# A change to a kernel

A Trainium2 kernel in raw Bass. Each change is traced through the code before it is run; then its result is given, and at the end why.

## The inputs

From the reference program:

~~~python
D_MODEL = 1024
BATCH = 1
SEQ = 1024
DEPTH = 1
DEC_BATCH = 8
DEC_SEQ = 8
PAST_LEN = 8192
PAGE_SIZE = 128
D_MIX = D_MODEL
D_RG = D_MIX // 2
D_SG = D_MIX - D_RG
RG_HEADS = 8
RG_HEAD_DIM = D_RG // RG_HEADS
SG_HEADS = 8
SG_HEAD_DIM = D_SG // SG_HEADS
CHUNK = 128
CONV_W = 4
LRU_C = 8.0
D_FF = 4 * D_MODEL
D_IN = 2 * D_RG + 2 * D_SG
EPS = 1e-6
kernel_name = 'hymba_rglru_gmlp_decoder_step'
_drawn_inputs = setup_inputs
def setup_inputs(seed: int = 0) -> dict:
    key = jax.random.key(seed)
    ks = jax.random.split(key, 32)
    f32 = jnp.float32
    def nrm(k, shape, scale):
        return jax.random.normal(k, shape, f32) * scale
    p_lru = jax.random.uniform(ks[12], (DEPTH, D_RG), f32, 0.9, 0.999)
    return {
        'x_prompt': nrm(ks[0], (BATCH, SEQ, D_MODEL), 1.0),
        'x_sample': nrm(ks[1], (DEC_BATCH, DEC_SEQ, D_MODEL), 1.0),
        'c_prompt': nrm(ks[2], (BATCH, D_MODEL), 1.0),
        'c_sample': nrm(ks[3], (DEC_BATCH, D_MODEL), 1.0),
        'state_conv': nrm(ks[4], (DEPTH, DEC_BATCH, CONV_W - 1, D_RG), 1.0),
        'state_rglru': nrm(ks[5], (DEPTH, DEC_BATCH, D_RG), 0.5),
        'w_ada': nrm(ks[6], (DEPTH, D_MODEL, 6 * D_MODEL), 0.5 * D_MODEL ** -0.5),
        'b_ada': nrm(ks[7], (DEPTH, 6 * D_MODEL), 0.1),
        'g_mix': 1.0 + nrm(ks[8], (DEPTH, D_MODEL), 0.1),
        'g_ffn': 1.0 + nrm(ks[9], (DEPTH, D_MODEL), 0.1),
        'w_in': nrm(ks[10], (DEPTH, D_MODEL, D_IN), D_MODEL ** -0.5),
        'conv_w': nrm(ks[11], (DEPTH, CONV_W, D_RG), CONV_W ** -0.5),
        'conv_b': nrm(ks[13], (DEPTH, D_RG), 0.02),
        'w_ra': nrm(ks[14], (DEPTH, RG_HEADS, RG_HEAD_DIM, RG_HEAD_DIM), RG_HEAD_DIM ** -0.5),
        'b_ra': nrm(ks[15], (DEPTH, RG_HEADS, RG_HEAD_DIM), 0.02),
        'w_ri': nrm(ks[16], (DEPTH, RG_HEADS, RG_HEAD_DIM, RG_HEAD_DIM), RG_HEAD_DIM ** -0.5),
        'b_ri': nrm(ks[17], (DEPTH, RG_HEADS, RG_HEAD_DIM), 0.02),
        'lru_l': jnp.log(p_lru) - jnp.log1p(-p_lru),
        'ln_v_g': 1.0 + nrm(ks[18], (DEPTH, D_SG), 0.1),
        'ln_v_b': nrm(ks[19], (DEPTH, D_SG), 0.02),
        'w_s': nrm(ks[20], (DEPTH, SG_HEADS, CHUNK, CHUNK), 0.5 * CHUNK ** -0.5),
        'b_s': 1.0 + nrm(ks[21], (DEPTH, SG_HEADS, CHUNK), 0.1),
        'g_rg': 1.0 + nrm(ks[22], (DEPTH, D_RG), 0.1),
        'g_sg': 1.0 + nrm(ks[23], (DEPTH, D_SG), 0.1),
        'w_out': nrm(ks[24], (DEPTH, D_MIX, D_MODEL), D_MIX ** -0.5),
        'w_ff1': nrm(ks[25], (DEPTH, D_MODEL, D_FF), D_MODEL ** -0.5),
        'w_ff2': nrm(ks[26], (DEPTH, D_FF, D_MODEL), D_FF ** -0.5),
        'g_final': 1.0 + nrm(ks[27], (D_MODEL,), 0.1),
    }
def setup_inputs(seed=0):
    import zlib
    import numpy as np
    out = dict(_drawn_inputs(seed))
    spreads = {}
    factors = {'b_ra': 8.0, 'b_ri': 8.0, 'ln_v_g': 7.918, 'ln_v_b': 8.0}
    for name, (base, spread) in spreads.items():
        noise = np.random.default_rng([zlib.crc32(name.encode()), seed]).standard_normal(out[name].shape)
        drawn = base * np.exp(spread * noise) if base else spread * noise
        out[name] = __import__('jax').numpy.asarray(drawn.astype(out[name].dtype))
    for name, factor in factors.items():
        out[name] = (out[name] * factor).astype(out[name].dtype)
    return out
~~~

## The kernel

This version passes the check below. Parts that the changes do not touch are left out, as marked.

~~~python
from contextlib import ExitStack
import concourse.bass as bass
from concourse import mybir
F32 = mybir.dt.float32
F32R = mybir.dt.float32r
ALU = mybir.AluOpType
ACT = mybir.ActivationFunctionType
P = 128
D = 1024
T_PROMPT = 1024
NB, TB = 8, 8
T_SAMPLE = NB * TB
T = T_PROMPT + T_SAMPLE
KD = D // P
# ... lines 15 to 21 left out
CHUNK = 128
# ... lines 23 to 25 left out
NC = 1 + NB
N_ADA = 6 * KD
ADA_EARLY = 2 * KD
GROUPS = [(0, 384), (384, 384), (768, 320)]
# ... lines 30 to 37 left out
V_GMIX, V_GFFN, V_GFIN, N_VECS = N_ADA, N_ADA + KD, N_ADA + 2 * KD, N_ADA + 3 * KD
TAILS = HALO + NB * HALO + 1 + NB
PIECE = 512
E_PIECES, L_PIECES = ADA_EARLY * P // PIECE, (N_ADA - ADA_EARLY) * P // PIECE
E_UNITS, L_UNITS = E_PIECES * KD // 2, L_PIECES * KD
# ... lines 43 to 69 left out
def plan_banks():
    turns, use = [0] * 8, {}
    def take(name, bank):
        use[name] = (bank, turns[bank])
        turns[bank] += 1
    take("cond", 6)
    for t in range(NT):
        for h in range(2):
            take(("x", t, h), (2 * t + h) % 6)
    for g, b in enumerate((7, 0, 1)):
        take(("bcx", g), b)
    for p in range(E_PIECES):
        take(("ap_early", p), 2 + p)
    take("vecs", 6)
    take("ada1", 6)
    def slot(i):
        if i in FIRST_SLOT:
            p = FIRST_SLOT.index(i)
            if p > 0:
                take(("turned", p - 1), 7)
            take(("ap", p), 6)
        if i == LAST_TURN:
            take(("turned", L_PIECES - 1), 7)
# ... lines 93 to 160 left out
    for q, bank in zip(range(12, 18), (2, 3, 4, 5, 6, 0)):
        take(("y", *Y_HALVES[q]), bank)
    return use, ff
USE, FF_TURN = plan_banks()
# ... lines 165 to 174 left out
def build(nc, a, out):
    with ExitStack() as ctx:
        sem = lambda name: ctx.enter_context(nc.semaphore(name))
        psum = [ctx.enter_context(nc.psum_tensor(f"bank{b}", [P, 512], F32)) for b in range(8)]
# ... lines 179 to 216 left out
        ada_e = at("ada_e", [ADA_EARLY, NC], tmp(3) + 2560)
        gain_m = at("gain_m", [KD, NC], tmp(3) + 3136)
# ... lines 219 to 253 left out
        vecs = const("vecs", [N_VECS])
        bada = vecs[:, 0:N_ADA]
# ... lines 256 to 316 left out
        piece_turned = sem("piece_turned")
        lam_exp = sem("lam_exp")
        lam_step = sem("lam_step")
        ada_ready = sem("ada_ready")
# ... lines 321 to 376 left out
        def claim(pe, name):
            bank, turn = USE[name]
            if turn > 0:
                pe.wait_ge(free[bank], turn)
            return psum[bank]
        def when_full(eng, name):
            bank, turn = USE[name]
            eng.wait_ge(full[bank], turn + 1)
            return psum[bank]
        def when_read(eng, name):
            bank, turn = USE[name]
            eng.wait_ge(free[bank], turn + 1)
# ... lines 389 to 391 left out
        def wait_ada_lo_read(eng, m):
            if m % KD == KD - 1:
                when_full(eng, ("ap", m // KD))
# ... lines 395 to 401 left out
        full_of = lambda name: full[USE[name][0]]
        free_of = lambda name: free[USE[name][0]]
# ... lines 404 to 414 left out
        def sum_x1_squares(eng, e, i):
# ... lines 416 to 421 left out
            e.tensor_tensor(cols(ss_x, g), cols(ss_x, g), sq_g[:, i % 2, 0:GROUPS[g][1]], ALU.add).then_inc(x1sum, 1)
# ... lines 423 to 426 left out
        def add_y(eng, e, n):
# ... lines 428 to 433 left out
            e.tensor_tensor(cols(ss_x, g), cols(ss_x, g), sq_g[:, n % 2, 0:GROUPS[g][1]], ALU.add).then_inc(ysum, 1)
        block = ctx.enter_context(nc.Block())
        @block.sync
        def _(sp):
            for t in range(NT):
                src = x_p[P * t:P * t + P] if t < NT - 1 else x_s
                sp.dma_start(xin[0:tile_rows(t), t, :], src).then_inc(x_in[t], 16)
            def unit(s, half, src, shape_k):
                if not (isinstance(half, int) and half == 0):
                    sp.wait_ge(lo_done[s], half)
                sp.dma_start(w_raw[:, s, :].rearrange("p (k n) -> p k n", k=shape_k), src).then_inc(raw_in[s], 16)
            def in_unit(n):
                if n == 2:
                    wait_lo(sp, 0)
                elif n > 2:
                    wait_lo(sp, n - 1)
                sp.dma_start(w_raw[:, raw_slot(n), :].rearrange("p (k n) -> p k n", k=KD),
                             w_in_v[:, :, unit_cols[n]:unit_cols[n] + P]).then_inc(raw_in[n % 2], 16)
            def late_unit(m):
                if m < 4:
                    when_full(sp, "ada1")
                else:
                    wait_ada_lo_read(sp, m - 4)
                c = ADA_EARLY * P + PIECE * (m // KD)
                sp.dma_start(ada_ring[:, m % 4, :], w_ada_v[:, m % KD, c:c + PIECE]).then_inc(ada_in[m % 4], 16)
            for u in range(E_UNITS):
                if u == E_UNITS - 2:
                    in_unit(0)
                k, c = u % (KD // 2) * 2, u // (KD // 2) * PIECE
                sp.dma_start(ada_w[:, u, :].rearrange("p (k n) -> p k n", k=2), w_ada_v[:, k:k + 2, c:c + PIECE]
# ... lines 464 to 469 left out
            for n in range(U_OUT, U_FF):
                o = (n - U_OUT) % KD
                if n == U_OUT:
                    wait_lo(sp, n - 1)
                if n == U_OUT + 1:
                    when_full(sp, ("ap", L_PIECES - 1))
# ... lines 476 to 483 left out
            with sp.Fori(0, FF_BLOCKS - 1) as b:
# ... lines 485 to 488 left out
            for t in [t for g in LAST_GROUPS for t in TILES_OF[g]]:
                when_read(sp, ("y", t, 0))
                when_read(sp, ("y", t, 1))
                dst = yp[P * t:P * t + P] if t < NT - 1 else ys
                sp.dma_start(dst, yout[0:tile_rows(t), t, :]).then_inc(stored, 16)
            sp.wait_ge(stored, 16 * NT)
            sp.wait_ge(tails_stored, 64)
        @block.gpsimd
        def _(pool):
# ... lines 498 to 537 left out
                g.tensor_tensor(ada_w_lo[:, u, :], ada_w[:, u, :], f32(early_hi(u)), ALU.subtract
                                ).then_inc(ada_lo_pool, 1)
            pool.wait_ge(hi_done[0], 1)
            g.tensor_tensor(w_lo[:, 0, :], w_raw[:, 0, :], f32(w_hi[:, 0, :]), ALU.subtract).then_inc(lo_done[0], 1)
            def late_lo(i):
                for m in slot_units(i):
# ... lines 544 to 550 stand in the diff
            for q, (m, op) in enumerate(((gain_m, ALU.mult), (ada_e[:, 0:KD], ALU.add))):
                if q > 0:
                    pool.wait_ge(hms_step, q)
                g.tensor_tensor(view, view, m[:, :, 1:NC].unsqueeze(3).to_broadcast([P, KD, NB, TB]), op
                                ).then_inc(hms_step, 1)
            pool.wait_ge(hms_hi, 1)
# ... lines 557 to 560 left out
            for j in range(JB):
                if j == 0:
                    when_read(pool, "rows512")
                    when_read(pool, "rowsum")
# ... lines 565 to 573 left out
                when_read(pool, ("xr", j, 2))
# ... lines 575 to 579 left out
                when_read(pool, ("gi", j, 2))
                g.tensor_tensor(ig[:, 0:SCAN_W], ig[:, 0:SCAN_W], xc[:, 0:SCAN_W], ALU.mult).then_inc(ix_done, 1)
                if j == 2:
                    when_read(pool, ("vt", NT - 1))
# ... lines 584 to 592 left out
            when_read(pool, ("mix", JB - 1, 2))
# ... lines 594 to 606 left out
            for i in range(KD, 3 * KD):
                sum_x1_squares(pool, g, i)
                if i == KD + 5:
                    when_read(pool, "tails")
                    n1, n2 = HALO, HALO + NB * HALO
                    pool.dma_start(out[2][0, 0], tails_out[0:n1, :]).then_inc(tails_stored, 16)
# ... lines 613 to 619 stand in the diff
                g.tensor_tensor(view, view, m[:, :, 1:NC].unsqueeze(3).to_broadcast([P, KD, NB, TB]), op
                                ).then_inc(hfs_step, 1)
            pool.wait_ge(hfs_hi, 1)
            g.tensor_tensor(act_lo[:, :, T_PROMPT:T], smp1[:], f32(act_hi[:, :, T_PROMPT:T]), ALU.subtract
                            ).then_inc(hfs_ready, 1)
# ... lines 625 to 648 left out
        def _(pe):
# ... lines 650 to 652 left out
            def turn_cond():
                pe.wait_ge(cond_in, 32)
                bank = claim(pe, "cond")
                for k in range(KD):
                    last = turn(bank[:, NC * k:NC * k + NC], cond_rows[0:NC, P * k:P * k + P], NC)
                last.then_inc(full_of("cond"), 1)
            pe.wait_ge(pool_set, 7)
            for t in range(NT):
# ... lines 661 to 664 left out
                for h in range(2):
                    bank = claim(pe, ("x", t, h))
# ... lines 667 to 669 left out
                    last.then_inc(full_of(("x", t, h)), 1)
            def spread_scale(name, scale, tiles):
                pe.wait_ge(rstd_done, SCALE_NO[scale])
                bank = claim(pe, name)
                for i, t in enumerate(tiles):
                    r = tile_rows(t)
                    last = turn(bank[:, P * i:P * i + r], rstd[0:r, t:t + 1].to_broadcast([r, P]), r)
                last.then_inc(full_of(name), 1)
            def sum_squares(name, squares, tiles):
                bank = claim(pe, name)
# ... lines 680 to 682 left out
                last.then_inc(full_of(name), 1)
            def small_rows():
                pe.wait_ge(rows512_in, 16 * N_ROW_LOADS)
                bank = claim(pe, "rows512")
                for j in range(JB):
                    last = turn(bank[:, R512 * j:R512 * j + R512], rows512[0:R512, P * j:P * j + P], R512)
                last.then_inc(full_of("rows512"), 1)
            def mixing_weights(half):
                pe.wait_ge(pool_set, 10)
                bank = claim(pe, f"ws{half}")
                for h in range(4):
                    last = turn(bank[:, CHUNK * h:CHUNK * h + CHUNK], ws_raw[:, 4 * half + h, :])
                last.then_inc(full_of(f"ws{half}"), 1)
            def mixing_corner():
                when_read(pe, "ws0")
                when_read(pe, "ws1")
                pe.wait_ge(eye_ready, 2)
                bank = claim(pe, "wsmall")
                mm(bank[0:64, 0:64], eye8[0:TB].rearrange("p b s -> p (b s)"), wsT[0:TB, :, 0:TB],
                   start=True, stop=True).then_inc(full_of("wsmall"), 1)
            def mixing_row_sums():
                bank = claim(pe, "rowsum")
# ... lines 705 to 708 left out
                last.then_inc(full_of("rowsum"), 1)
            def turn_piece(bank, c0):
                for i in range(PIECE // P):
                    last = mm(bank[:, NC * (c0 + i):NC * (c0 + i) + NC], pieces[PB:PE_ROWS, P * i:P * i + P],
                              sel[PB:PE_ROWS, :], start=True, stop=True)
                return last
# ... lines 715 to 717 left out
            turn(claim(pe, "vecs")[:, 0:N_VECS], vec_rows[0:N_VECS, :], N_VECS).then_inc(full_of("vecs"), 1)
            pe.wait_ge(silu_ready, 1)
            pe.wait_ge(eye_ready, 2)
            for u in range(E_UNITS):
                p, q = u // (KD // 2), u % (KD // 2)
                if q == 0:
                    bank = claim(pe, ("ap_early", p))
                pe.wait_ge(ada_lo_dve if u in DVE_UNITS else ada_lo_pool,
                           DVE_UNITS.index(u) + 1 if u in DVE_UNITS else POOL_UNITS.index(u) + 1)
                for part in range(2):
                    src = early_hi(u) if part == 0 else ada_w_lo[:, u, :]
                    for k in range(2):
                        last = mm(bank[0:2 * NC, 0:PIECE], silu2[:, 2 * q + k, :], src[:, PIECE * k:PIECE * k + PIECE],
                                  start=(q == 0 and part == 0 and k == 0), stop=(q == KD // 2 - 1 and part == 1 and k == 1))
                    if part == 0:
                        last.then_inc(ada_hi_read, 1)
                if q == KD // 2 - 1:
                    last.then_inc(full_of(("ap_early", p)), 1)
                if q == KD // 2 - 2 and p > 0:
                    when_read(pe, ("ap_early", p - 1))
                    if p == 1:
                        ada1_bank = claim(pe, "ada1")
                    turn_piece(ada1_bank, PIECE // P * (p - 1)).then_inc(piece_turned, 1)
            when_read(pe, ("ap_early", E_PIECES - 1))
            turn_piece(ada1_bank, PIECE // P * (E_PIECES - 1)).then_inc(full_of("ada1"), 1)
            def split_product(bank, n, w, rhs, k, first, final):
                mm(bank[:, 0:n], w(w_hi), rhs(act_hi if rhs_act[0] else h_hi), start=first, stop=False)
                mm(bank[:, 0:n], w(w_hi), rhs(act_lo if rhs_act[0] else h_lo), start=False, stop=False)
                return mm(bank[:, 0:n], w(w_lo), rhs(act_hi if rhs_act[0] else h_hi), start=False, stop=final)
            rhs_act = [True]
            def project(bank, s, g, wait_k=None):
                c, n = GROUPS[g]
                for k in range(KD):
# ... lines 751 to 756 left out
            def slot():
                i = slots[0]
                slots[0] += 1
                if i in FIRST_SLOT and i > FIRST_SLOT[0] or i == LAST_TURN:
                    p = FIRST_SLOT.index(i) - 1 if i in FIRST_SLOT else L_PIECES - 1
                    when_read(pe, ("ap", p))
                    turn_piece(claim(pe, ("turned", p)), 0).then_inc(full_of(("turned", p)), 1)
                if i in FIRST_SLOT:
                    claim(pe, ("ap", PIECE_OF[i]))
                for m in slot_units(i):
                    p, k = m // KD, m % KD
                    bank = psum[USE["ap", p][0]]
                    pe.wait_ge(ada_lo_pool, len(POOL_UNITS) + m + 1)
                    mm(bank[0:2 * NC, 0:PIECE], silu2[:, k, :], ada_hi[:, m % 2, :], start=(k == 0), stop=False
                       ).then_inc(ada_hi_read, 1)
                    mm(bank[0:2 * NC, 0:PIECE], silu2[:, k, :], ada_lo[:, m % 4, :], start=False, stop=(k == KD - 1)
                       ).then_inc(full_of(("ap", p)) if k == KD - 1 else ada_lo_read, 1)
# ... lines 774 to 781 left out
            def v_by_token(t):
                bank = claim(pe, ("vt", t))
# ... lines 784 to 786 left out
                last.then_inc(full_of(("vt", t)), 1)
            def in_tile(name, j, n, after=()):
                pe.wait_ge(lo_done[n % 2], n // 2 + 1)
                for g in range(3):
                    bank = claim(pe, (name, j, g))
                    project(bank, n % 2, g).then_inc(full_of((name, j, g)), 1)
                    for f in after[g:g + 1]:
                        f()
            for g in range(3):
                for j in range(2):
# ... lines 797 to 803 left out
                    project(claim(pe, ("v", j, g)), j, g, wait_k).then_inc(full_of(("v", j, g)), 1)
# ... lines 805 to 807 left out
            for j in range(JB):
# ... lines 809 to 814 left out
                if j == 0:
                    for jj in range(2, JB):
                        for g in range(3):
                            when_read(pe, ("v", jj, g))
                in_tile("xr", j, U_RG + 2 * j, [lambda g=g: after_group(g, False) for g in range(3)])
                in_tile("yg", j, U_RG + 2 * j + 1, [lambda g=g: after_group(g, True) for g in range(3)])
                if j == JB - 1:
                    pe.wait_ge(v_norm, NT + 2)
                    for jj in range(JB):
                        for g in range(2):
                            bank = claim(pe, ("mix", jj, g))
# ... lines 826 to 830 left out
                            last.then_inc(full_of(("mix", jj, g)), 1)
                        bank = claim(pe, ("mix", jj, 2))
# ... lines 833 to 837 left out
                        last.then_inc(full_of(("mix", jj, 2)), 1)
# ... lines 839 to 841 left out
                for i, name in enumerate(("gr", "gi")):
                    for g, (c, n) in enumerate(SCAN_GROUPS):
                        bank = claim(pe, (name, j, g))
                        mm(bank[:, 0:n], gate_w[:, i, j, :], xc[:, c:c + n],
                           start=True, stop=True).then_inc(full_of((name, j, g)), 1)
# ... lines 847 to 853 left out
            for j, g in SG_ORDER[3 * (JB - 2):]:
                if g == 0:
                    wait_lo(pe, U_U + j)
                project(claim(pe, ("u", j, g)), (U_U + j) % 2, g).then_inc(full_of(("u", j, g)), 1)
# ... lines 858 to 863 left out
            def out_group(n, o, g):
# ... lines 865 to 873 left out
                project(bank, n % 2, g, wait_k if o == 0 else None).then_inc(full_of(("out", o, g)), 1)
            def turn_tails():
# ... lines 876 to 879 left out
                last.then_inc(full_of("tails"), 1)
# ... lines 881 to 900 left out
            def hidden(b, first=False):
                rhs_act[0] = True
                for c, g in FIRST_ORDER if first else HIDDEN_ORDER:
# ... lines 904 to 911 left out
                    project(psum[3 * c + g], c, g, wait_k).then_inc(full[3 * c + g], 1)
# ... lines 913 to 942 left out
            def turn_y(q):
                t, h = Y_HALVES[q]
                r = tile_rows(t)
                bank = claim(pe, ("y", t, h))
                for i in range(4):
                    last = turn(bank[0:r, P * i:P * i + P], xg[:, 4 * h + i, P * t:P * t + r])
                last.then_inc(full_of(("y", t, h)), 1)
            last_b = FF_BLOCKS - 1
            rhs_act[0] = False
            for n, (g, o) in enumerate(LAST_ORDER):
# ... lines 953 to 960 left out
                for k in range(2):
                    last = split_product(psum[bank], width, lambda t: t[:, h, 512 * k + P * i:512 * k + P * i + P],
# ... lines 963 to 977 left out
        def _(act):
            s = nc.scalar
            act.dma_start(cond_rows[0:1, :], a["c_prompt"]).then_inc(cond_in, 16)
            act.dma_start(cond_rows[1:NC, :], a["c_sample"]).then_inc(cond_in, 16)
            loads = [(0, N_ADA, a["b_ada"][0]), (V_GMIX, KD, a["g_mix"][0]), (V_GFFN, KD, a["g_ffn"][0]),
# ... lines 983 to 986 left out
            for t in range(NT):
# ... lines 988 to 992 left out
                if t == 4:
                    bank = when_full(act, "cond")
                    s.activation(silu[:], bank[:, 0:KD * NC].rearrange("p (k c) -> p k c", k=KD), ACT.Sigmoid
                                 ).then_inc(silu_step, 1)
                if t == 6:
                    when_read(act, "cond")
                    s.activation(silu2[:, :, 0:NC], silu[:], ACT.Copy).then_inc(silu_step, 1)
            def root(name, scale, tiles, d):
                bank = when_full(act, name)
# ... lines 1002 to 1004 left out
                for i, (r, t0, t1) in enumerate(parts):
                    ins = s.activation(std[0:r, t0:t1], bank[0:r, t0:t1], ACT.Sqrt, bias=eps[0:r, :], scale=1.0 / d)
                ins.then_inc(free_of(name), 1)
            def split_hi(slot, half, src_read, raw=None):
                act.wait_ge(raw_in[slot], 16 * (half + 1))
                if src_read is not None:
                    act.wait_ge(*src_read)
                s.activation(w_hi[:, slot, :], w_raw[:, slot if raw is None else raw, :], ACT.Copy
                             ).then_inc(hi_done[slot], 1)
            def full_at(name):
                bank, turn = USE[name]
                return full[bank], turn + 1
            act.wait_ge(x_sq, NT)
            act.wait_ge(pool_set, 5)
            for r, t0, t1 in by_rows(range(NT)):
                ins = s.activation(std[0:r, t0:t1], ssq[0:r, t0:t1], ACT.Sqrt, bias=eps[0:r, :], scale=1.0 / D)
            ins.then_inc(std_done, 1)
            def piece_out(name, read):
                bank = when_full(act, name)
                if read is not None:
                    act.wait_ge(*read)
                s.activation(pieces[PB:PE_ROWS, :], bank[0:2 * NC, 0:PIECE], ACT.Copy).then_inc(free_of(name), 1)
            for u in range(E_UNITS):
                if u == E_UNITS - 2:
                    split_hi(0, 0, None)
                act.wait_ge(ada_w_in[u], 16)
                if u >= 4:
                    act.wait_ge(ada_hi_read, u - 3)
                s.activation(early_hi(u), ada_w[:, u, :], ACT.Copy).then_inc(ada_hi_done, 1)
                if u % 4 == 2 and u > 4:
                    p = u // 4 - 1
                    piece_out(("ap_early", p), (piece_turned, p) if p > 0 else None)
            piece_out(("ap_early", E_PIECES - 1), (piece_turned, E_PIECES - 1))
            def late_hi(m):
                act.wait_ge(ada_in[m % 4], 16 * (m // 4 + 1))
                if m < 2:
                    wait_lo(act, 1)
                else:
                    act.wait_ge(ada_hi_read, E_UNITS + m - 1)
                s.activation(ada_hi[:, m % 2, :], ada_ring[:, m % 4, :], ACT.Copy).then_inc(ada_hi_done, 1)
            slots = [0]
            def slot():
                i = slots[0]
                slots[0] += 1
                if i in FIRST_SLOT and i > FIRST_SLOT[0] or i == LAST_TURN:
                    p = FIRST_SLOT.index(i) - 1 if i in FIRST_SLOT else L_PIECES - 1
                    bank = when_full(act, ("turned", p))
                    c = PIECE // P
                    s.activation(ada_late[:, c * p:c * p + c, :], bank[:, 0:c * NC].rearrange("p (m c) -> p m c", c=NC),
                                 ACT.Copy).then_inc(free_of(("turned", p)), 1)
                if i in LAST_SLOT:
                    p = LAST_SLOT.index(i)
                    piece_out(("ap", p), full_at(("turned", p - 1)) if p > 0 else None)
                for m in slot_units(i):
                    if m + 2 < L_UNITS:
# ... lines 1060 to 1066 stand in the diff
                    s.activation(act_hi[:, :, T_PROMPT:T], xn[:, :, T_PROMPT:T], ACT.Copy).then_inc(hms_hi, 1)
                act.wait_ge(hm_mod, i + 1)
                n = GROUPS[g][1] if g < 2 else PROMPT_G2
                s.activation(blk(act_hi, k, g, n), blk(xn, k, g, n), ACT.Copy).then_inc(hm_hi, 1)
            def norm_hi_items(n0, n1):
                for i in range(n0, n1):
                    if i == 2 * KD + 3:
# ... lines 1074 to 1084 left out
            def v_out(j, g):
                bank = when_full(act, ("v", j, g))
                s.activation(blk(V, j, g), bank[:, 0:GROUPS[g][1]], ACT.Copy).then_inc(free_of(("v", j, g)), 1)
                slot()
            def split_in(n, src):
                split_hi(n % 2, n // 2, full_at(src), raw_slot(n))
# ... lines 1091 to 1101 left out
            def v_copy(t):
                bank = when_full(act, ("vt", t))
                r = tile_rows(t)
                s.activation(V[0:r, :, P * t:P * t + P], bank[0:r, :].rearrange("p (j d) -> p j d", j=JB),
                             ACT.Copy).then_inc(free_of(("vt", t)), 1)
            for j in range(JB):
                if j > 0:
                    act.wait_ge(term_done, j)
                for g in range(2):
                    bank = when_full(act, ("xr", j, g))
                    c, n = GROUPS[g]
                    s.activation(row[:, row_tok + c:row_tok + c + n], bank[:, 0:n], ACT.Copy
                                 ).then_inc(free_of(("xr", j, g)), 1)
                    slot()
                bank = when_full(act, ("xr", j, 2))
                c = row_tok + GROUPS[2][0]
                s.activation(row[:, c:c + PROMPT_G2], bank[:, 0:PROMPT_G2], ACT.Copy)
                s.activation(smp(row, seg0 + HALO, TB), by_sample(bank[:, PROMPT_G2:PROMPT_G2 + T_SAMPLE]), ACT.Copy
                             ).then_inc(free_of(("xr", j, 2)), 1)
                slot()
                split_in(U_RG + 2 * j + 2, ("xr", j, 2))
                when_read(act, ("xr", j, 2))
# ... lines 1124 to 1130 left out
                for g in range(3):
                    bank = when_full(act, ("yg", j, g))
                    s.activation(blk(RG, j, g), bank[:, 0:GROUPS[g][1]], ACT.Gelu_apprx_tanh
                                 ).then_inc(free_of(("yg", j, g)), 1)
# ... lines 1135 to 1141 left out
                for name, dst, bias in (("gr", rr, R_BRA), ("gi", ig, R_BRI)):
                    for g, (c, n) in enumerate(SCAN_GROUPS):
                        bank = when_full(act, (name, j, g))
                        s.activation(dst[:, c:c + n], bank[:, 0:n], ACT.Sigmoid, bias=r5[:, j, bias:bias + 1]
                                     ).then_inc(free_of((name, j, g)), 1)
                when_read(act, ("gr", j, 2))
# ... lines 1148 to 1173 left out
            def branch_hi(g, j0=0, j1=JB):
                act.wait_ge(*full_at(("u", JB - 1, g)))
# ... lines 1176 to 1220 left out
            def tails_copy():
                bank = when_full(act, "tails")
                s.activation(tails_out[0:TAILS, :], bank[0:TAILS, :], ACT.Copy).then_inc(free_of("tails"), 1)
# ... lines 1224 to 1245 left out
            def hidden_hi(b, pair, next_unit=None, first=False):
                def next_hi(c):
                    split_hi(c, next_unit, (full[3 * c + 2], ff1_turn(b) + 1))
                for i, (c, g) in enumerate(FIRST_ORDER if first else HIDDEN_ORDER):
# ... lines 1250 to 1256 left out
                    s.activation(relu[:, i % 2, 0:n], psum[bank][:, 0:n], ACT.Relu).then_inc(relu_done, 1)
# ... lines 1258 to 1261 left out
            def back_hi(b, next_unit):
                for h in range(2):
                    if next_unit is not None:
                        split_hi(h, next_unit, (full[5], ff2_turn(b) + 2 * h + 2))
# ... lines 1266 to 1273 left out
            def y_out(q):
                t, h = Y_HALVES[q]
                r = tile_rows(t)
                bank = when_full(act, ("y", t, h))
                act.wait_ge(rstd_done, SCALE_NO["y", LAST_GROUPS[q // 6]])
                s.activation(yout[0:r, t, 512 * h:512 * h + 512], bank[0:r, :], ACT.Copy, scale=rstd[0:r, t:t + 1]
                             ).then_inc(free_of(("y", t, h)), 1)
            for n, (g, o) in enumerate(LAST_ORDER):
# ... lines 1282 to 1291 left out
                s.activation(blk(xg, o, g), blk(xT, o, g), ACT.Copy, scale=vecs[:, V_GFIN + o:V_GFIN + o + 1]
# ... lines 1293 to 1304 left out
        def _(dve):
            v = nc.vector
            for t in range(NT):
                if t == 4:
                    dve.wait_ge(pool_set, 9)
                    v.tensor_copy(eye8[0:TB], ident[0:TB, 0:TB].unsqueeze(1).to_broadcast([TB, NB, TB])
                                  ).then_inc(eye_ready, 1)
                    v.tensor_tensor(sel[PB:PE_ROWS, :], ident[PB:PE_ROWS, PB:PB + NC], ident[PB:PE_ROWS, PB + NC:PB + 2 * NC],
                                    ALU.add).then_inc(eye_ready, 1)
                r = tile_rows(t)
                for h in range(2):
                    bank = when_full(dve, ("x", t, h))
                    v.tensor_copy(xT[:, 4 * h:4 * h + 4, P * t:P * t + r],
                                  bank[:, 0:4 * r].rearrange("p (k c) -> p k c", k=4)).then_inc(free_of(("x", t, h)), 1)
                if t == 5:
                    dve.wait_ge(silu_step, 1)
                    bank = when_full(dve, "cond")
                    v.tensor_tensor(silu[:], silu[:], bank[:, 0:KD * NC].rearrange("p (k c) -> p k c", k=KD), ALU.mult
                                    ).then_inc(free_of("cond"), 1)
                if t == 7:
                    dve.wait_ge(silu_step, 2)
                    v.tensor_tensor(silu2[:, :, NC:2 * NC], silu[:], f32(silu2[:, :, 0:NC]), ALU.subtract
                                    ).then_inc(silu_ready, 1)
            def inverse(scale, tiles):
                for i, (r, t0, t1) in enumerate(by_rows(tiles)):
                    ins = v.reciprocal(rstd[0:r, t0:t1], std[0:r, t0:t1])
                ins.then_inc(rstd_done, 1)
            dve.wait_ge(std_done, 1)
            inverse("x", range(NT))
            when_read(dve, ("x", NT - 1, 0))
            when_read(dve, ("x", NT - 1, 1))
# ... lines 1336 to 1340 left out
            for g in range(3):
                if g == 1:
                    bank = when_full(dve, "vecs")
                    v.tensor_copy(vecs[:], bank[:, 0:N_VECS]).then_inc(free_of("vecs"), 1)
                bank = when_full(dve, ("bcx", g))
                for k in range(KD):
                    ins = v.tensor_tensor(blk(xn, k, g), blk(xT, k, g), bank[:, 0:GROUPS[g][1]], ALU.mult)
                    if k == KD - 1:
                        ins.then_inc(free_of(("bcx", g)), 1)
                    if (KD * g + k) % 3 == 2:
                        early_lo(next(early_units))
            for u in early_units:
                early_lo(u)
            def split_lo(slot, half, raw=None):
                dve.wait_ge(hi_done[slot], half + 1)
                v.tensor_tensor(w_lo[:, slot, :], w_raw[:, slot if raw is None else raw, :], f32(w_hi[:, slot, :]),
# ... lines 1357 to 1371 stand in the diff
            pending = [None]
            def norm_items(n0, n1):
                def lower(i):
                    dve.wait_ge(norm_hi, i + 1)
                    g, k = i // KD, i % KD
                    n = GROUPS[g][1] if g < 2 else PROMPT_G2
                    v.scalar_tensor_tensor(blk(act_lo, k, g, n), tmp1[:, i % 2, 0:n], ada_late[:, KD + k, 0:1],
                                           f32(blk(act_hi, k, g, n)), ALU.add, ALU.subtract).then_inc(act_ready, 1)
                for i in range(n0, n1):
                    g, k = i // KD, i % KD
                    bank = when_full(dve, ("bcx1", g))
                    if i == 2 * KD:
                        dve.wait_ge(tails_stored, 64)
                        sc = bank[:, PROMPT_G2:PROMPT_G2 + T_SAMPLE]
                        v.tensor_tensor(smp1[:], xT[:, :, T_PROMPT:T],
                                        sc.unsqueeze(1).to_broadcast([P, KD, T_SAMPLE]), ALU.mult
# ... lines 1388 to 1391 left out
                    v.scalar_tensor_tensor(tmp1[:, i % 2, 0:n], blk(xT, k, g, n), gain_f[:, k, 0:1],
                                           bank[:, 0:n], ALU.mult, ALU.mult).then_inc(norm_tmp, 1)
# ... lines 1394 to 1403 left out
                dve.wait_ge(hm_hi, i + 1)
                v.tensor_tensor(blk(act_lo, k, g, n), blk(xn, k, g, n), f32(blk(act_hi, k, g, n)), ALU.subtract
                                ).then_inc(hm_ready, 1)
            for g in range(3):
                when_read(dve, ("bcx", g))
# ... lines 1409 to 1419 stand in the diff
            split_in(3)
            bank = when_full(dve, "rows512")
            v.tensor_copy(r5[:], bank[:, 0:JB * R512].rearrange("p (j r) -> p j r", j=JB)
                          ).then_inc(free_of("rows512"), 1)
            when_read(dve, "rows512")
            raw_l = r5[:, :, R_LRU]
            v.scalar_tensor_tensor(lam[:, 0, :], raw_l, -1.0, raw_l, ALU.mult, ALU.max).then_inc(lam_step, 1)
            for half in range(2):
                bank = when_full(dve, f"ws{half}")
                v.tensor_copy(wsT[:, 4 * half:4 * half + 4], bank[:].rearrange("p (h t) -> p h t", h=4)
                              ).then_inc(free_of(f"ws{half}"), 1)
            split_in(4)
            bank = when_full(dve, "wsmall")
            small = bank[0:64, 0:64].rearrange("p (h t) -> p h t", h=HEADS).unsqueeze(2).to_broadcast([64, HEADS, NB, TB])
            mask = own[0:64].unsqueeze(1).unsqueeze(3).to_broadcast([64, HEADS, NB, TB])
            v.tensor_tensor(ws64[0:64], small, mask, ALU.mult).then_inc(free_of("wsmall"), 1)
            bank = when_full(dve, "rowsum")
            dve.wait_ge(bs_in, 32)
            for j in range(JB):
                ins = v.scalar_tensor_tensor(mix_b[:, j, :], bank[:, CHUNK * j:CHUNK * j + CHUNK],
                                             r5[:, j, R_LNB:R_LNB + 1], mix_b[:, j, :], ALU.mult, ALU.add)
            ins.then_inc(free_of("rowsum"), 1)
            split_in(5)
            steps = [1]
            def step(ins):
                steps[0] += 1
                ins.then_inc(lam_step, 1)
# ... lines 1447 to 1449 left out
            step(v.tensor_scalar(num, u, 2.0, None, ALU.add))
            step(v.reciprocal(num, num))
            step(v.tensor_tensor(s1, u, num, ALU.mult))
            step(v.tensor_tensor(s2, s1, s1, ALU.mult))
            step(v.tensor_scalar(ser, s2, 1.0 / 17.0, None, ALU.mult))
            for d in (15, 13, 11, 9, 7, 5, 3):
                step(v.scalar_tensor_tensor(ser, ser, 1.0 / d, s2, ALU.add, ALU.mult))
            step(v.scalar_tensor_tensor(ser, ser, 1.0, s1, ALU.add, ALU.mult))
            step(v.tensor_scalar(low, raw_l, 0.0, None, ALU.min))
            step(v.scalar_tensor_tensor(low, ser, -2.0, low, ALU.mult, ALU.add))
            step(v.tensor_scalar(decay[:], low, LRU_C, None, ALU.mult))
            step(v.tensor_scalar(decay_n[:], low, -LRU_C, None, ALU.mult))
            assert steps[0] == LAM_STEPS
            def v_stats(t):
                when_read(dve, ("vt", t))
# ... lines 1465 to 1468 left out
            for j in range(JB):
                split_in(U_RG + 2 * j + 2)
                for k in range(1, CONV_W):
                    dve.wait_ge(tap_done, 4 * j + k)
                    v.scalar_tensor_tensor(xc[:, 0:SCAN_W], row[:, k:k + SCAN_W], r5[:, j, R_CW + k:R_CW + k + 1],
                                           xc[:, 0:SCAN_W], ALU.mult, ALU.add).then_inc(tap_done, 1)
# ... lines 1475 to 1477 left out
                else:
# ... lines 1479 to 1483 left out
                    for t in range(NT):
                        r = tile_rows(t)
                        v.tensor_scalar(V[0:r, :, P * t:P * t + P], V[0:r, :, P * t:P * t + P], mv[0:r, t, 0:1],
                                        v_std[0:r, t:t + 1], ALU.subtract, ALU.mult).then_inc(v_norm, 1)
                split_in(U_RG + 2 * j + 3)
                if j == JB - 1:
                    for jj in range(JB):
                        gain = r5[:, jj, R_LNG:R_LNG + 1]
                        for g in range(2):
                            bank = when_full(dve, ("mix", jj, g))
                            v.scalar_tensor_tensor(
                                V[:, jj, 512 * g:512 * g + 512].rearrange("p (c t) -> p c t", t=CHUNK),
                                bank[:].rearrange("p (c t) -> p c t", t=CHUNK), gain,
                                mix_b[:, jj, :].unsqueeze(1).to_broadcast([P, 4, CHUNK]), ALU.mult, ALU.add
                            ).then_inc(free_of(("mix", jj, g)), 1)
                        bank = when_full(dve, ("mix", jj, 2))
                        v.scalar_tensor_tensor(
                            by_sample(V[:, jj, T_PROMPT:T]), by_sample(bank[:, 0:T_SAMPLE]), gain,
                            mix_b[:, jj, 0:TB].unsqueeze(1).to_broadcast([P, NB, TB]), ALU.mult, ALU.add
                        ).then_inc(free_of(("mix", jj, 2)), 1)
                dve.wait_ge(act_chain, 2 * j + 2)
                v.scalar_tensor_tensor(row[:, 0:SCAN_W], row[:, 0:SCAN_W], 1.0, rr[:, 0:SCAN_W],
                                       ALU.add, ALU.mult).then_inc(q_done, 1)
                dve.wait_ge(root_done, j + 1)
                dve.wait_ge(ix_done, j + 1)
                v.tensor_tensor(ig[:, 1:SCAN_W], row[:, 1:SCAN_W], ig[:, 1:SCAN_W], ALU.mult).then_inc(term_done, 1)
                v.memset(smp(aa, seg0 - 1, 1), 0.0).then_inc(scan_done, 1)
                dve.wait_ge(term_done, j + 1)
                v.tensor_copy(smp(ig, seg0 - 1, 1), r5[:, j, R_H0:R_H0 + NB].unsqueeze(2)).then_inc(scan_done, 1)
                dve.wait_ge(scan_done, 3 * j + 2)
                v.tensor_tensor_scan(rr[:, 0:SCAN_W], aa[:, 0:SCAN_W], ig[:, 0:SCAN_W], 0.0, ALU.mult, ALU.add
                                     ).then_inc(scan_done, 1)
                dve.wait_ge(scan_done, 3 * j + 3)
                when_read(dve, ("yg", j, 2))
                v.tensor_tensor(RG[:, j, 0:T_PROMPT], RG[:, j, 0:T_PROMPT], rr[:, 0:T_PROMPT], ALU.mult)
                v.tensor_tensor(by_sample(RG[:, j, T_PROMPT:T]), by_sample(RG[:, j, T_PROMPT:T]), smp(rr, seg0, TB),
                                ALU.mult).then_inc(rg_done, 1)
            def gate(j, g):
                bank = when_full(dve, ("u", j, g))
                v.tensor_tensor(blk(V, j, g), bank[:, 0:GROUPS[g][1]], blk(V, j, g), ALU.mult
                                ).then_inc(free_of(("u", j, g)), 1)
            def add_sg(i):
# ... lines 1526 to 1531 left out
                v.tensor_tensor(cols(ss_sg, g), cols(ss_sg, g), sq_g[:, i % 2, 0:GROUPS[g][1]], ALU.add
                                ).then_inc(sgsum, 1)
            def norm_rg(g, j0=0, j1=JB):
                bank = when_full(dve, ("bcrg", g))
                for j in range(j0, j1):
                    v.scalar_tensor_tensor(blk(RG, j, g), blk(RG, j, g), r5[:, j, R_GRG:R_GRG + 1],
                                           bank[:, 0:GROUPS[g][1]], ALU.mult, ALU.mult).then_inc(rg_norm, 1)
                if j1 == JB:
                    release(("bcrg", g), rg_norm, JB * (g + 1))
            def norm_sg(g, j0=0, j1=JB):
# ... lines 1542 to 1545 left out
                bank = when_full(dve, ("bcsg", g))
                for j in range(j0, j1):
                    v.scalar_tensor_tensor(blk(V, j, g), blk(V, j, g), r5[:, j, R_GSG:R_GSG + 1],
                                           bank[:, 0:GROUPS[g][1]], ALU.mult, ALU.mult).then_inc(sg_norm, 1)
                    if g == 0 and j > 0:
                        lower(j - 1)
                if g == 0:
                    lower(JB - 1)
                if j1 == JB:
                    release(("bcsg", g), sg_norm, JB * (g + 1))
            def late_modulation():
# ... lines 1557 to 1563 stand in the diff
            def scale(name, scale_name, tiles):
                when_read(dve, name)
                inverse(scale_name, tiles)
            for i, (j, g) in enumerate(SG_ORDER):
                gate(j, g)
                if i > 0:
                    add_sg(i - 1)
                if i in (1, 3, 4):
# ... lines 1572 to 1576 left out
                    v.tensor_tensor(ss_rg[:], sq_rg[:, 0, 0:T] if jr == 1 else ss_rg[:], sq_rg[:, jr % 2, 0:T], ALU.add
# ... lines 1578 to 1592 left out
            def add_out(o, g):
                gt = ada_late[:, o, :]
                bank = when_full(dve, ("out", o, g))
                n = GROUPS[g][1] if g < 2 else PROMPT_G2
                ins = v.scalar_tensor_tensor(blk(xT, o, g, n), bank[:, 0:n], gt[:, 0:1], blk(xT, o, g, n),
                                             ALU.mult, ALU.add)
                if g < 2:
                    ins.then_inc(free_of(("out", o, g)), 1)
# ... lines 1601 to 1603 left out
                v.tensor_tensor(by_sample(smp_t[:]), by_sample(bank[:, PROMPT_G2:PROMPT_G2 + T_SAMPLE]),
                                gt[:, 1:NC].unsqueeze(2).to_broadcast([P, NB, TB]), ALU.mult
                                ).then_inc(free_of(("out", o, 2)), 1)
                when_read(dve, ("out", o, 2))
                v.tensor_tensor(xT[:, o, T_PROMPT:T], xT[:, o, T_PROMPT:T], smp_t[:], ALU.add).then_inc(x1_smp, 1)
# ... lines 1609 to 1633 left out
            def hidden_square(b, next_unit=None, first=False):
                for i, (c, g) in enumerate(FIRST_ORDER if first else HIDDEN_ORDER):
# ... lines 1636 to 1642 left out
                    v.scalar_tensor_tensor(sqr[:, i % 2, 0:n], psum[bank][:, 0:n], 0.0, relu[:, i % 2, 0:n],
                                           ALU.max, ALU.mult).then_inc(free[bank], 1)
                    if next_unit is not None and g == 2 and not first:
                        split_lo(c, next_unit)
            def add_back(b, o, g):
# ... lines 1648 to 1650 left out
                ins = v.scalar_tensor_tensor(blk(xT, o, g, n), psum[bank][:, 0:n], ada_late[:, 3 * KD + o, 0:1],
                                             blk(xT, o, g, n), ALU.mult, ALU.add)
                if g == 2:
                    ins = v.tensor_tensor(smp_acc[:, o, :], smp_acc[:, o, :],
                                          psum[bank][:, PROMPT_G2:PROMPT_G2 + T_SAMPLE], ALU.add)
                ins.then_inc(free[bank], 1)
# ... lines 1657 to 1671 left out
            def y_out(q):
# ... lines 1673 to 1676 left out
                v.tensor_scalar(yout[0:r, t, 512 * h:512 * h + 512], bank[0:r, :], rstd[0:r, t:t + 1], None, ALU.mult
                                ).then_inc(free_of(("y", t, h)), 1)
            for m, (g, o) in enumerate(LAST_ORDER):
# ... lines 1680 to 1685 left out
                ins = v.scalar_tensor_tensor(blk(xT, o, g, n), psum[bank][:, 0:n], ada_late[:, 3 * KD + o, 0:1],
                                             blk(xT, o, g, n), ALU.mult, ALU.add)
                if g == 2:
                    ins = v.tensor_tensor(smp_acc[:, o, :], smp_acc[:, o, :],
                                          psum[bank][:, PROMPT_G2:PROMPT_G2 + T_SAMPLE], ALU.add)
                ins.then_inc(free[bank], 1)
                if g == 2:
# ... lines 1693 to 1695 left out
                    v.tensor_tensor(by_sample(smp_t[:]), by_sample(smp_acc[:, o, :]),
                                    ada_late[:, 3 * KD + o, 1:NC].unsqueeze(2).to_broadcast([P, NB, TB]),
                                    ALU.mult).then_inc(y_smp, 1)
                    dve.wait_ge(y_smp, 2 * o + 1)
                    v.tensor_tensor(xT[:, o, T_PROMPT:T], xT[:, o, T_PROMPT:T], smp_t[:], ALU.add).then_inc(y_smp, 1)
# ... lines 1701 to 1731 left out
~~~

## The check

Each version is built for the chip and then run in the instruction-level simulator with its race detector on. The run must end, and the outputs must be finite and agree with the reference within bounds. A version can fail by a data race, a semaphore race, a deadlock, NaN or inf, wrong values, a read of memory that it has not written, or a refusal by the build. The simulator fills memory that was never written with NaN and refuses most reads of bytes that still belong to an earlier tile. The race detector takes semaphore waits and drains, with what follows from them, as order. Queue order serves between TensorE's matmuls and transposes, except in the row-tile case below; on another engine it does not order a compute instruction's write after an earlier compute instruction's read, whatever the distance. It also counts as data races, when nothing orders them, two engines on one PSUM bank and 32-partition quadrant, reads included; two matmuls from different row tiles of one tiling mode into one bank and quadrant; and two Pool instructions in which different Q7 cores both read or both write the same 16 partitions, the cores being counted from each operand's start partition. A wait on an engine's compute instruction covers its earlier compute instructions. Most reads of SBUF or PSUM bytes last written under another tensor's name are refused, padding included.

## Change 1, to the kernel above

~~~diff
--- before.py
+++ after.py
@@ -544,7 +544,7 @@
                     pool.wait_ge(ada_hi_done, E_UNITS + m + 1)
                     g.tensor_tensor(ada_lo[:, m % 4, :], ada_ring[:, m % 4, :], f32(ada_hi[:, m % 2, :]),
                                     ALU.subtract).then_inc(ada_lo_pool, 1)
-            pool.wait_ge(ada_ready, 1)
+            pool.wait_ge(ada_ready, 3)
             for gi in range(3):
                 when_read(pool, ("bcx", gi))
             view = xn[:, :, T_PROMPT:T].rearrange("p k (b t) -> p k b t", t=TB)
@@ -613,7 +613,7 @@
                     pool.dma_start(out[5][0].rearrange("b t d -> (b t) d"), tails_out[n1:n2, :]).then_inc(tails_stored, 16)
                     pool.dma_start(out[3][0], tails_out[n2:n2 + 1, :]).then_inc(tails_stored, 16)
                     pool.dma_start(out[6][0], tails_out[n2 + 1:n2 + 1 + NB, :]).then_inc(tails_stored, 16)
-            pool.wait_ge(ada_ready, 3)
+            pool.wait_ge(ada_ready, 5)
             view = smp1[:].rearrange("p k (b t) -> p k b t", t=TB)
             for q, (m, op) in enumerate(((gain_f, ALU.mult), (ada_late[:, KD:2 * KD], ALU.add))):
                 pool.wait_ge(hfs_step, q + 1)
@@ -1060,7 +1060,7 @@
                         late_hi(m + 2)
             for i in range(NORM_ITEMS):
                 g, k = i // KD, i % KD
-                if i == 2:
+                if i == 4:
                     split_hi(1, 0, full_at("ada1"))
                 if i == KD:
                     act.wait_ge(hms_step, 2)
@@ -1357,15 +1357,23 @@
                                 ALU.subtract).then_inc(lo_done[slot], 1)
             def split_in(n):
                 split_lo(n % 2, n // 2, raw_slot(n))
-            bank = when_full(dve, "ada1")
-            v.tensor_tensor(ada_e[:], bank[:, 0:ADA_EARLY * NC].rearrange("p (m c) -> p m c", c=NC),
-                            bada[:, 0:ADA_EARLY].unsqueeze(2).to_broadcast([P, ADA_EARLY, NC]), ALU.add
-                            ).then_inc(free_of("ada1"), 1)
-            when_read(dve, "ada1")
-            v.scalar_tensor_tensor(gain_m[:], ada_e[:, KD:2 * KD], 1.0,
-                                   vecs[:, V_GMIX:V_GMIX + KD].unsqueeze(2).to_broadcast([P, KD, NC]), ALU.add, ALU.mult
-                                   ).then_inc(ada_ready, 1)
-            dve.wait_ge(ada_ready, 1)
+            def early_modulation(m0, m1, k0, k1):
+                bank = psum[USE["ada1"][0]]
+                ins = v.tensor_tensor(ada_e[:, m0:m1, :], bank[:, NC * m0:NC * m1].rearrange("p (m c) -> p m c", c=NC),
+                                      bada[:, m0:m1].unsqueeze(2).to_broadcast([P, m1 - m0, NC]), ALU.add)
+                if m1 < ADA_EARLY:
+                    ins.then_inc(ada_ready, 1)
+                    dve.wait_ge(ada_ready, 1)
+                else:
+                    ins.then_inc(free_of("ada1"), 1)
+                    when_read(dve, "ada1")
+                v.scalar_tensor_tensor(gain_m[:, k0:k1, :], ada_e[:, KD + k0:KD + k1], 1.0,
+                                       vecs[:, V_GMIX + k0:V_GMIX + k1].unsqueeze(2).to_broadcast([P, k1 - k0, NC]),
+                                       ALU.add, ALU.mult).then_inc(ada_ready, 1)
+            first_k = KD - PIECE // P
+            dve.wait_ge(piece_turned, E_PIECES - 1)
+            early_modulation(0, ADA_EARLY - PIECE // P, 0, first_k)
+            dve.wait_ge(ada_ready, 2)
             def release(name, done, count):
                 dve.wait_ge(done, count)
                 dve.sem_inc(free_of(name), 1)
@@ -1409,11 +1417,15 @@
             for i in range(NORM_ITEMS):
                 g, k = i // KD, i % KD
                 n = GROUPS[g][1] if g < 2 else PROMPT_G2
+                if i == first_k:
+                    when_full(dve, "ada1")
+                    early_modulation(ADA_EARLY - PIECE // P, ADA_EARLY, first_k, KD)
+                    dve.wait_ge(ada_ready, 3)
                 v.tensor_scalar(blk(xn, k, g, n), blk(xn, k, g, n), gain_m[:, k, 0:1], ada_e[:, k, 0:1],
                                 ALU.mult, ALU.add).then_inc(hm_mod, 1)
                 if i > 0:
                     lower_hm(i - 1)
-                if i == 3:
+                if i == 5:
                     split_lo(1, 0)
             lower_hm(NORM_ITEMS - 1)
             split_in(2)
@@ -1557,7 +1569,7 @@
                 when_read(dve, ("turned", L_PIECES - 1))
                 v.tensor_tensor(ada_late[:], ada_late[:], bada[:, ADA_EARLY:N_ADA].unsqueeze(2)
                                 .to_broadcast([P, N_ADA - ADA_EARLY, NC]), ALU.add).then_inc(ada_ready, 1)
-                dve.wait_ge(ada_ready, 2)
+                dve.wait_ge(ada_ready, 4)
                 v.scalar_tensor_tensor(gain_f[:], ada_late[:, 2 * KD:3 * KD], 1.0,
                                        vecs[:, V_GFFN:V_GFFN + KD].unsqueeze(2).to_broadcast([P, KD, NC]), ALU.add, ALU.mult
                                        ).then_inc(ada_ready, 1)
~~~

### Trace

1. Hunks in order.
- Pool: the wait before the sample modulation goes from `ada_ready` 1 to 3.
- Pool: the wait before the `gain_f` step goes from `ada_ready` 3 to 5.
- ACT: `split_hi(1, 0, full_at("ada1"))` moves from item 2 to item 4.
- DVE: the single read of bank "ada1" becomes `early_modulation`, called twice. The first call follows `dve.wait_ge(piece_turned, E_PIECES - 1)`. `early_modulation`, over its two calls, touches `ada_e`, `gain_m`, `vecs`, `ada_ready`, `free_of("ada1")`.
- DVE: the second call sits at `i == first_k`, after `when_full(dve, "ada1")`; `split_lo(1, 0)` moves from item 3 to item 5.
- DVE: the wait in `late_modulation` goes from `ada_ready` 2 to 4.

2. Constants. KD = 8, NC = 9, ADA_EARLY = 16, PIECE // P = 4, E_PIECES = 16·128/512 = 4, E_UNITS = 4·8/2 = 16, first_k = 4. The calls are `early_modulation(0, 12, 0, 4)` and `early_modulation(12, 16, 4, 8)`. `take("ada1", 6)` puts "ada1" in bank 6, after "cond" and "vecs", so its turn is 2. The "ap_early" pieces use banks 2 to 5.

3. The writers of bank 6 on TensorE. `turn_piece` writes `bank[:, NC * (c0 + i):NC * (c0 + i) + NC]` for i in 0..3, on all 128 partitions. The in-loop call is guarded by `q == KD // 2 - 2 and p > 0`, so q = 2.
- u = 6 (p = 1): claim, c0 = 0, columns 0 to 36, `piece_turned` = 1.
- u = 10 (p = 2): c0 = 4, columns 36 to 72, `piece_turned` = 2.
- u = 14 (p = 3): c0 = 8, columns 72 to 108, `piece_turned` = 3.
- After the loop: `when_read(pe, ("ap_early", E_PIECES - 1))`, then c0 = 12, columns 108 to 144, with `then_inc(full_of("ada1"), 1)`.

4. Are the bytes of the first call written? It reads `bank[:, 0:108]` after `piece_turned` ≥ 3, an increment attached to the last matmul of the third turn. Columns 0 to 108 come from the first three turns, so the read-after-write is closed by that wait. Each matmul has `start=True, stop=True`; it clears written-bits and not data, and nothing accumulates, so the values in those columns stay.

5. Is that read ordered against the fourth turn into the same bank? The fourth turn waits only on `free[5]` through `when_read(pe, ("ap_early", 3))`. That increment comes from ACT's `piece_out(("ap_early", E_PIECES - 1), (piece_turned, E_PIECES - 1))`, which waits on `full` of bank 5 and `piece_turned` ≥ 3. Its earlier waits include `ada_w_in`, `ada_hi_read`, `when_read(act, "cond")` and those before `std_done`. The PE side of the early loop waits on `ada_lo_dve`, incremented by `early_lo`, whose last call (`for u in early_units: early_lo(u)`) comes before `early_modulation` in DVE's program. So every DVE event that the fourth turn follows is older than the new read. No printed line makes PE wait on `ada_ready`, and the claim of bank 6 was taken once, at p = 1. The fourth turn is not ordered after the read.

6. The other direction. Between `early_lo` and the new read, DVE's only new wait is `piece_turned` ≥ 3. The removed block began with `bank = when_full(dve, "ada1")`, the wait on `full[6]` ≥ 3 that covered the fourth turn. The new function takes `bank = psum[USE["ada1"][0]]` with no such wait. Earlier DVE waits (`when_full` of "vecs", "bcx", the `early_lo` inputs) all precede the fourth turn. The body of `early_lo` is left out; it feeds the units whose matmuls come before the fourth turn, so it cannot follow that turn. The read is not ordered after the fourth turn either.

7. What that pair is. The DVE read covers bank 6, partitions 0 to 127, columns 0 to 108; the matmuls write bank 6, partitions 0 to 127, columns 108 to 144. The columns are disjoint, but all four quadrants of one bank are shared. The Trainium skill, "PSUM — Partial Sum Buffer", states that two engines on one bank and quadrant collide even at different addresses and that guarding must be by bank and quadrant. The check counts this as a data race. With no semaphore chain either way, the pair is unordered on every schedule.

8. The second call. `when_full(dve, "ada1")` precedes the read of columns 108 to 144, which follows all four turns. Its `then_inc(free_of("ada1"), 1)` takes `free[6]` to 3, and the next user, `claim(pe, ("ap", 0))` at turn 3, waits for that value. A wait on this DVE instruction covers the first read too. The reuse of bank 6 is sound.

9. Slices of `ada_e` and `gain_m`. First call: writes `ada_e[:, 0:12]`, waits `ada_ready` ≥ 1, then `gain_m[:, 0:4]` from `ada_e[:, 8:12]`. Items 0 to 3 read `gain_m[:, k]` and `ada_e[:, k]` for k = 0..3, after `dve.wait_ge(ada_ready, 2)`. Second call: writes `ada_e[:, 12:16]`, waits `when_read(dve, "ada1")`, then `gain_m[:, 4:8]` from `ada_e[:, 12:16]`; item 4 follows `dve.wait_ge(ada_ready, 3)`. The written slices are disjoint from what items 0 to 3 read. `vecs` is written at `g == 1` of the earlier loop; the wait for `piece_turned` ≥ 3 covers that copy, since PE's claim of "ada1" at p = 1 waits for `free[6]` ≥ 2, which the copy increments. Each operand has one PSUM tensor input at most, and shapes are [128, 12, 9], [128, 4, 9].

10. Counting `ada_ready`, all increments on DVE: 1 (first add), 2 (first gain), 3 (second gain), 4 (late add), 5 (`gain_f`). The second add increments `free[6]` instead. Waits: DVE 1, 2, 3, 4, each directly after its increment; Pool 3 before reading all of `gain_m` and `ada_e[:, 0:KD]`; Pool 5 before `gain_f`. Every value maps to one increment, and the counts agree.

11. Can the moved items deadlock? ACT's item 4 waits on `full[6]` ≥ 3 from PE, which needs nothing from the modulation loop. DVE's item 5 runs `lower_hm(4)`, which needs `hm_hi` ≥ 5 from ACT's item 4, itself preceded by `split_hi(1, 0, ...)`; then `split_lo(1, 0)` finds `hi_done[1]` ≥ 1. ACT's `act.wait_ge(hms_step, 2)` at item 8 needs Pool, which needs `ada_ready` ≥ 3 from DVE's item 4; that item needs only `lower_hm(2)` and ACT's item 2 before it. The waits of the first "v" projection on PE are left out. No cycle appears in the printed lines.

12. Weighing. Counts, slices and the moved splits close. One fault remains: the first `early_modulation` read of bank 6 against the fourth `turn_piece` into the same bank and quadrants, with no wait in either direction. It is structural, comes early in the run, and precedes any output comparison. The forecast is a data race reported as a PSUM bank conflict between VectorE and TensorE.

Verdict before the run: it fails with a data race (chance of passing: 4 in 100).

### Result

The version failed with a data race.

~~~text
PsumBankConflict: PSUM bank conflict (core 0): PE WRITE(bank6) and the earlier DVE READ(bank6) both use PSUM bank 6, partitions 0-31, and nothing orders them: the earlier instruction is DVE instruction #59 and engine PE is only synchronized with DVE instructions through #58.
Prior Instruction I-6538 : DVE TensorTensor wait:S[piece_turned]>=3 out=[dt.float32@ada_e_76_set:[[144, 128], [1, 108]]] in=[dt.float32@bank6_set:[[512, 128], [1, 108]], dt.float32@vecs_99_set:[[72, 128], [1, 12], [0, 9]]] op=AluOpType.add  update:S[ada_ready]++1
Current Instruction I-1150 :  PE Matmult wait:S[bank5_free]>=4 out=[dt.float32@bank6_set+108:[[512, 128], [1, 9]]] in=[dt.float32@sel_101_set+576:[[9, 18], [1, 9]], dt.float32@pieces_112_set+32768:[[512, 18], [1, 128]]] start_tensor_calc=True stop_tensor_calc=True tile_size=(32, 128) tile_position=(64, 0) 
~~~

## Trying a fix

Steps 5 to 7 found it: DVE instruction #59, the first `early_modulation` read, against the fourth turn's write at `bank6_set+108`, whose wait `bank5_free` >= 4 reaches DVE only through #58. PE needs a wait on that read; DVE waiting on `full` would undo the early start.

~~~diff
--- before.py
+++ after.py
@@ -740,4 +740,5 @@
                     turn_piece(ada1_bank, PIECE // P * (p - 1)).then_inc(piece_turned, 1)
             when_read(pe, ("ap_early", E_PIECES - 1))
+            pe.wait_ge(ada_ready, 1)
             turn_piece(ada1_bank, PIECE // P * (E_PIECES - 1)).then_inc(full_of("ada1"), 1)
             def split_product(bank, n, w, rhs, k, first, final):
~~~

`ada_ready` reaches 1 on the first add, so the fourth turn follows the read, which follows the third turn. That add needs only `piece_turned` 3, already posted, so no cycle arises. Increment 2 follows DVE's own wait for 1, so the count is safe. The second read keeps `when_full`. The remaining risk is an overlap of memory in left-out lines, now that items 0 to 3 may run before the fourth turn; it looks small. Chance of passing: 88 in 100.

The patched version passed the check.

The run confirms the one added wait, though not on a chip. It cures the fault: the last turn follows the first read, and items 0 to 3 still need no fourth turn. Given up is any overlap of that turn with the read, which sharing the bank forbids anyway. The forecast's "That add needs only `piece_turned` 3" is too narrow: the add also follows DVE's earlier work, such as `for u in early_units: early_lo(u)`, which closes no cycle.

## Why change 1 failed

The rule comes from the Trainium skill, "PSUM — Partial Sum Buffer": two engines on one bank and 32-partition quadrant collide even at disjoint columns. In the original kernel `when_full(dve, "ada1")` held the read until the last turn had completed; the change removed that wait from the first read. On a chip, if the two accesses overlap in time, that page says the collision error is raised and the reader mostly gets wrong data (not run).

The trace in hindsight. The forecast of the trace was right; steps 5 to 7 decided it. Step 6 argued about `early_lo`, whose body is left out; the message settles that the pair is unordered. Step 11 left TensorE's waits in the first "v" projection open. The patched version keeps ScalarE's `if i == 4` and VectorE's `if i == 5` and its run ends, so the moved splits close no cycle there. Step 11's "that item needs only `lower_hm(2)` and ACT's item 2 before it" is too narrow: the second call also waits in `when_full(dve, "ada1")` for the fourth turn, which needs nothing from the modulation items, so the verdict is unchanged. The trace named no second fault, and the run of the patched version showed none.

To carry over. When a read of a PSUM bank is moved ahead of the wait that marks the bank full, list every matmul still to come into the 32-partition quadrants of that bank that the read uses: each needs a semaphore order with the read, or another bank or quadrant, since disjoint columns in the same quadrant do not separate two engines.
